# A change to a kernel

A Trainium2 kernel in raw Bass. Each change is traced through the code before it is run; then its result is given, and at the end why.

## The inputs

From the reference program:

~~~python
D_MODEL = 2048
BATCH = 1
SEQ = 256
DEPTH = 1
N_MIXERS = 3
PLE_DIM = 256
NORM_EPS = 1e-6
NEG_INF = -1e30
TINY = 1e-30
Q_BLOCK = 128
N_BUCKETS = 32
BUCKET_MAX_DIST = 2048
N_BIAS_HEADS = 16
LRU_WIDTH = D_MODEL
LRU_BLOCKS = 8
LRU_BLOCK_W = LRU_WIDTH // LRU_BLOCKS
CONV_W = 4
LRU_C = 8.0
DIL_PATTERNS = ((128, 1), (512, 4), (2048, 16))
N_DIL = len(DIL_PATTERNS)
DIL_HEADS = 16
DIL_HEAD_DIM = 64
DIL_WIDTH = DIL_HEADS * DIL_HEAD_DIM
DIL_IN_COLS = N_DIL * 3 * DIL_WIDTH + DIL_WIDTH
NSA_HEADS = 16
NSA_KV_GROUPS = 4
NSA_REP = NSA_HEADS // NSA_KV_GROUPS
NSA_HEAD_DIM = 128
NSA_WIDTH = NSA_HEADS * NSA_HEAD_DIM
NSA_KV_WIDTH = NSA_KV_GROUPS * NSA_HEAD_DIM
CMP_BLOCK = 32
CMP_STRIDE = 16
CMP_HIDDEN = 512
SEL_BLOCK = 64
SEL_TOPK = 16
WIN = 512
SEL_QCHUNK = 16
FORCE_BONUS = 1e4
NSA_SPLITS = (NSA_WIDTH,) + (NSA_KV_WIDTH,) * 6 + (3 * NSA_HEADS, NSA_WIDTH)
NSA_IN_COLS = sum(NSA_SPLITS)
N_BRANCHES = 3
POOL_WINDOWS = (2, 4, 8, 16)
N_POOL_GROUPS = 4
def setup_inputs(seed=0):
    out = dict(first_inputs(seed))
    for name, value in second_inputs(seed + 1).items():
        if name != "x":
            out[name + "_2"] = value
    return out
def setup_inputs(seed=0):
    import zlib
    import numpy as np
    out = dict(_drawn_inputs(seed))
    spreads = {}
    factors = {'a_b_r': 32.078, 'a_b_i': 8.0, 'pool_scale_2': 3.157, 'rel_bias_2': 2.752}
    for name, (base, spread) in spreads.items():
        noise = np.random.default_rng([zlib.crc32(name.encode()), seed]).standard_normal(out[name].shape)
        drawn = base * np.exp(spread * noise) if base else spread * noise
        out[name] = jnp.asarray(drawn.astype(out[name].dtype))
    for name, factor in factors.items():
        out[name] = (out[name] * factor).astype(out[name].dtype)
    return out
~~~

## The kernel

This version passes the check below. Parts that the changes do not touch are left out, as marked.

~~~python
from contextlib import ExitStack
import numpy as np
import concourse.bass as bass
from concourse import mybir
F32 = mybir.dt.float32
F32R = mybir.dt.float32r
BF16 = mybir.dt.bfloat16
ALU = mybir.AluOpType
ACT = mybir.ActivationFunctionType
AX_X = mybir.AxisListType.X
P = 128
T = 256
D = 2048
KT = D // P
# ... lines 15 to 41 left out
N_SPLIT = 4
# ... lines 43 to 75 left out
class Queue:
# ... lines 77 to 80 left out
    def put(self, make, after=(), signal=True):
        if signal:
            self.count += 1
        self.items.append((make, [t for t in after if t is not None], (self.done, 1) if signal else None))
        return (self.done, self.count) if signal else None
    def put_dma(self, make, sem, after=()):
        sem[1] += 16
        self.items.append((make, [t for t in after if t is not None], (sem[0], 16)))
        return (sem[0], sem[1])
    def play(self, engine):
        seen = {}
        for make, after, inc in self.items:
            for sem, value in after:
                if seen.get(sem.name, 0) < value:
                    engine.wait_ge(sem, value)
                    seen[sem.name] = value
            if make is None:
# ... lines 98 to 103 left out
        self.src = src
# ... lines 105 to 108 left out
def build(nc, x_in, p_in, vec_in, cst_in, ahead_in, onehot_in, table_in, rev_dram,
          ple_proj, ple_gate, a_in, a_r, a_i, a_out, w_in, w_tail, pool_w, w_branch, w_gate, w_out, w_up, w_down,
          gain3_in, out):
    with ExitStack() as ctx:
# ... lines 113 to 132 left out
        tmp = [fixed(f"tmp{i}", [P, 2 * T]) for i in range(4)]
# ... lines 134 to 137 left out
        squares = fixed("squares", [P, 2 * T])
# ... lines 139 to 148 left out
        def pair(name, kts, offset, offset_lo=None):
            lo_at = offset + kts * T * 4 if offset_lo is None else offset_lo
            return at(name + "_hi", [P, kts, T], F32R, offset), at(name + "_lo", [P, kts, T], F32R, lo_at)
        u1_hi, u1_lo = pair("u1", KT, region_a)
        g_hi, g_lo = pair("g", KT, region_b)
        h_hi, h_lo = pair("h", KT, region_a)
        u2_hi, u2_lo = pair("u2", KT, region_b)
        b_hi, b_lo = pair("b", 2 * HALF // P, region_a)
        mix_hi, mix_lo = pair("mix", KT, region_a)
        u3_hi, u3_lo = pair("u3", KT, region_b)
# ... lines 159 to 166 left out
        xc = at("xc", [P, 4, T], F32, o + 2048)
        xc_hi, xc_lo = pair("xc", 4, o + 6144)
# ... lines 169 to 191 left out
        gates = at("gates", [P, 4, T], F32, o + 14336)
        gain3_row = at("gain3_row", [P, D], F32, region_c + MLP // 2 // P * T * 4)
        pool_u = at("pool_u", [P, 4, T], F32, y_base)
        conv_z = at("conv_z", [P, 4, T], F32, y_base)
        d_lo = at("d_lo", [P, 4, T], F32R, y_base + 4096)
        conv_y = at("conv_y", [P, 4, T], F32, y_base + 4096)
        conv_u = at("conv_u", [P, 4, T], F32, y_base + 8192)
# ... lines 199 to 204 stand in the diff
        tensor = Queue(sem("tensor_done"))
        stage_in = [[sem(f"stage_in{i}"), 0] for i in range(N_STAGE)]
        second_half_in = [sem("second_half_in"), 0]
        vec_loaded = [sem("vec_loaded"), 0]
        cst_loaded = [sem("cst_loaded"), 0]
        x_in_sem = [[sem(f"x_in{i}"), 0] for i in range(KT // 2)]
        late_in = [sem("late_in"), 0]
# ... lines 212 to 214 left out
        def act(out, in_, func, after=(), bias=None, scale=None, accum=None):
            kw = {}
            if bias is not None:
                kw["bias"] = bias
            if scale is not None:
                kw["scale"] = scale
            if accum is not None:
                kw["accum_out"] = accum
            return scalar.put(lambda e: e.activation(out, in_, func, **kw), after)
        def tt(out, a, b, op, after=()):
            return vector.put(lambda e: e.tensor_tensor(out, a, b, op), after)
        def ts(out, a, s1, s2, op0, op1, after=()):
            if s2 is None:
                return vector.put(lambda e: e.tensor_scalar(out, a, s1, None, op0), after)
            return vector.put(lambda e: e.tensor_scalar(out, a, s1, s2, op0, op1), after)
        def stt(out, a, s, b, op0, op1, after=()):
            return vector.put(lambda e: e.scalar_tensor_tensor(out=out, in0=a, scalar=s, in1=b, op0=op0, op1=op1), after)
        def vec_do(make, after=()):
            return vector.put(make, after)
        def mm(out, lhs, rhs, start, stop, after=(), signal=False):
# ... lines 235 to 242 left out
        def split(hi, lo, src, after=()):
            t_hi = act(hi, src, ACT.Copy, after)
            return tt(lo, src, as32(hi), ALU.subtract, [t_hi])
        def split_later(hi, lo, src, after, then):
            t_hi = act(hi, src, ACT.Copy, after)
            soon(1, lambda: then(tt(lo, src, as32(hi), ALU.subtract, [t_hi])))
        tiles = []
# ... lines 250 to 255 left out
        def soon(delay, fn):
            if delay == 0:
                fn()
            else:
                job(now[0] + delay, fn)
        def job(step, fn):
            jobs.setdefault(step, []).append(fn)
        def load_tile(n):
            slot = n % N_STAGE
            before = [split_done[n - N_STAGE]] if n >= N_STAGE else []
            ks, cols, src = tiles[n].ks, tiles[n].cols, tiles[n].src
            halves = [slice(0, ks // 2), slice(ks // 2, ks)] if n == 0 else [slice(0, ks)]
            dst = stage[:, slot, 0:cols].rearrange("p (k n) -> p k n", k=ks)
            tiles[n].landed = []
            for i, half in enumerate(halves):
                tiles[n].landed.append(sp_q.put_dma(lambda e, half=half: e.dma_start(dst[:, half, :], src[:, half, :]),
                                                    stage_in[slot] if i == 0 else second_half_in, before))
        def split_tile(n):
            slot, buf, cols = n % N_STAGE, n % N_SPLIT, tiles[n].cols
            free = [tile_done[n - N_SPLIT]] if n >= N_SPLIT else []
            halves = [(0, cols // 2), (cols // 2, cols)] if n == 0 else [(0, cols)]
            for landed, (a, b) in zip(tiles[n].landed, halves):
                src = stage[:, slot, a:b]
                hi = w_hi[:, buf, a:b]
                t_hi = act(hi, src, ACT.Copy, [landed] + free)
                split_done[n] = tt(w_lo[:, buf, a:b], src, as32(hi), ALU.subtract, [t_hi])
                first_half_split.setdefault(n, split_done[n])
            if n + N_STAGE < len(tiles):
                load_tile(n + N_STAGE)
        def multiply_tile(n):
            buf = n % N_SPLIT
            tile = tiles[n]
            products = tile.products(w_hi[:, buf, :], w_lo[:, buf, :])
            half = len(products) // 2
            for i, (out_, lhs, rhs, start, stop) in enumerate(products):
                after = []
                if i == 0:
                    after = [first_half_split[n]] + tile.needs(0)
                elif i == half:
                    after = [split_done[n]] + tile.needs(1)
                if i == half - 1:
                    half_done[0] = mm(out_, lhs, rhs, start, stop, after, signal=True)
# ... lines 298 to 304 stand in the diff
            per = WCOLS // CHUNK
            for i in range(0, kts, per):
                src = w[i * P:(i + per) * P, c0:c0 + CHUNK].rearrange("(k p) n -> p k n", p=P)
                def products(hi, lo, i=i):
                    got = []
                    order = [(dk, j) for dk in range(per) for j in range(CHUNK // P)]
                    if i + per == kts:
                        order.sort(key=lambda o: o[1])
                    for dk, j in order:
                        kt = i + dk
                        c = dk * CHUNK + j * P
                        o_ = acc[s][j // 2][:, j % 2, :]
                        wh, wl = hi[:, c:c + P], lo[:, c:c + P]
                        xh, xl = act_hi[:, k0 + kt, :], act_lo[:, k0 + kt, :]
                        got += [(o_, wh, xh, kt == 0 and j % 2 == 0, False), (o_, wh, xl, False, False),
# ... lines 320 to 335 stand in the diff
            for n, tile in enumerate(t_ for pair_ in zip(a, b) for t_ in pair_):
# ... lines 337 to 344 stand in the diff
                got = []
                for b in range(2):
                    for e in range(2):
                        for kk in range(2):
                            kt = 2 * b + kk
                            c = kt * 256 + e * P
                            o_ = banks[b][:, e, :]
                            wh, wl = hi[:, c:c + P], lo[:, c:c + P]
                            got += [(o_, wh, act_hi[:, kt, :], kk == 0 and e == 0, False),
                                    (o_, wh, act_lo[:, kt, :], False, False),
                                    (o_, wl, act_hi[:, kt, :], False, kk == 1)]
                return got
            tiles.append(Tile(src, 4, WCOLS, products, needs))
# ... lines 358 to 363 stand in the diff
        def flat(ap):
            return ap.rearrange("p k t -> p (k t)")
        def both(rstd):
            return rstd[:, :].unsqueeze(1).broadcast_to([P, 2, T])
        def square_sums(bank, parts, after, first=True, last=True):
            todo = [(part, t_) for part in parts for t_ in range(TOK_TILES)]
            for i, (part, t_) in enumerate(todo):
                t = mm(misc[bank][:, T + t_:T + t_ + 1], part[:, t_ * P:(t_ + 1) * P], ones[:, 0:1],
                       first and i == 0, last and i >= len(todo) - TOK_TILES, list(after) + [misc_free[bank]],
                       signal=i == len(todo) - 1)
            return t
        def rms_columns(bank, after):
            t = act(rstd_col[:, :], misc[bank][:, T:T + TOK_TILES], ACT.Sqrt, after, bias=c_of("eps"), scale=1.0 / D)
            t = vec_do(lambda e: e.reciprocal(rstd_col[:, :], rstd_col[:, :]), [t])
            return tt(rstd_diag[:, :, :], c_of("ident").unsqueeze(1).broadcast_to([P, TOK_TILES, P]),
                      rstd_col[:, :].unsqueeze(2).broadcast_to([P, TOK_TILES, P]), ALU.mult, [t])
        def rms_row(bank, after):
            return mm(misc[bank][:, 0:T], ones[:, :], flat(rstd_diag[:, :, :]), True, True, after, signal=True)
        def plan_rms_u(key, sums, readers):
            def columns():
                state["diag"] = rms_columns(0, [state["sums"]])
            def row():
                t = rms_row(0, [state["diag"]])
                state[key] = misc_free[0] = act(rstd_u[:, :], misc[0][:, 0:T], ACT.Copy, [t] + readers())
            def summed():
                state["sums"] = sums()
            summed()
            soon(1, columns)
            soon(2, row)
        def load_sqrt():
            act(dummy[:, :], c_of("eps"), ACT.Sqrt, [(cst_loaded[0], 16)])
        def gained_split(kt, gain, hi, lo, after, ready, delay):
            got = [act(hi[:, kt + d, :], x[:, kt + d, :], ACT.Copy, after, scale=v_of(gain, kt + d)) for d in range(2)]
            def lows():
                for d in range(2):
                    ready[kt + d] = stt(lo[:, kt + d, :], x[:, kt + d, :], v_of(gain, kt + d),
                                        as32(hi[:, kt + d, :]), ALU.mult, ALU.subtract, [got[d]])
            soon(delay, lows)
# ... lines 402 to 404 left out
        t_ones = vec_do(lambda e: e.memset(ones[:, :], 1.0))
        act(dummy[:, :], ones[:, 0:1], ACT.Copy, [t_ones])
        t_xb_pad = vec_do(lambda e: e.memset(xb[:, :, 0:CONV_W - 1], 0.0))
        def softplus(step):
            lam = vec[:, VEC["lam"][0]:VEC["lam"][0] + KT]
            e_, z_, z2_, s_ = (sp[:, i, :] for i in range(4))
            def argument():
                t = act(e_, lam, ACT.Abs, [t_vec])
                t = act(e_, e_, ACT.Exp, [t], scale=-1.0)
                t = ts(z_, e_, 2.0, None, ALU.add, None, [t])
                t = vec_do(lambda e: e.reciprocal(z2_, z_), [t])
                t = tt(z_, z2_, e_, ALU.mult, [t])
                tt(z2_, z_, z_, ALU.mult, [t])
                state["series"] = vec_do(lambda e: e.memset(s_, 1.0 / 17), [])
            def term(odd):
                t = tt(s_, s_, z2_, ALU.mult, [state["series"]])
                state["series"] = ts(s_, s_, 1.0 / odd, None, ALU.add, None, [t])
            def result():
                t = tt(s_, s_, z_, ALU.mult, [state["series"]])
                t = ts(e_, lam, -1.0, 0.0, ALU.mult, ALU.max, [t])
                t = stt(z_, s_, 2.0, e_, ALU.mult, ALU.add, [t])
                t = ts(decay, z_, LRU_C, None, ALU.mult, None, [t])
                state["decay"] = ts(neg_decay, z_, -LRU_C, None, ALU.mult, None, [t])
            job(step, argument)
            odds = range(15, 0, -2)
            for n, odd in enumerate(odds):
                job(step + 1 + n, lambda odd=odd: term(odd))
            job(step + 1 + len(odds), result)
# ... lines 433 to 439 stand in the diff
            gained_split(2 * j, "norm_pre", u1_hi, u1_lo, [(x_in_sem[j][0], 16), t_vec], u1_ready, 0)
        def first_squares(j):
            b = tmp[j % 4]
            t = act(b[:, :], flat(x[:, 2 * j:2 * j + 2, :]), ACT.Square, [(x_in_sem[j][0], 16)] + tmp_free[j % 4])
            if j == 0:
                sq["t"] = vec_do(lambda e: e.tensor_copy(squares[:, :], b[:, :]), [t])
            else:
                sq["t"] = tt(squares[:, :], squares[:, :], b[:, :], ALU.add, [t, sq["t"]])
            tmp_free[j % 4] = [sq["t"]]
        def first_rms():
            plan_rms_u("rstd0", lambda: square_sums(0, all_squares(), [sq["t"], t_ones, (cst_loaded[0], 16)]), list)
        for j in range((AHEAD + 1) // 2, KT // 2):
            job(2 * j - AHEAD, lambda j=j: first_gain(j))
        for j in range(KT // 2):
            job(j + 3, lambda j=j: first_squares(j))
        job(11, first_rms)
        softplus(16)
        xc_ready, h_ready, xb_free = {}, {}, {}
        def xb_epilogue(c):
            def go(s):
                got = [tt(xb[:, 2 * b:2 * b + 2, CONV_W - 1:], acc[s][b][:, :, :], both(rstd_u), ALU.mult,
                          [tile_done[-1], state["rstd0"], t_xb_pad] + xb_free.get(c - 1, [])) for b in range(2)]
                evacuated(s, got)
                state["xb", c] = got
                if c == 0:
                    plan_conv(0, 1)
            return go
        def plan_conv(c, delay):
            for n in range(4):
# ... lines 469 to 477 stand in the diff
                for j in js:
                    kt = 4 * c + j
                    w_ = v_of("a_conv_w", kt * CONV_W + i)
                    if i == 0:
                        state["conv", j] = act(xc[:, j, :], xb[:, j, 0:T], ACT.Identity,
                                               [state["xb", c][j // 2], state.get("xc_free")],
                                               bias=v_of("a_conv_b", kt), scale=w_)
                    else:
                        state["conv", j] = stt(xc[:, j, :], xb[:, j, i:i + T], w_, xc[:, j, :], ALU.mult, ALU.add,
                                               [state["conv", j]])
            xb_free[c] = [state["conv", js[-1]]]
        def recurrence_gate(buf, w, name, key, n, c):
            def go():
                got = [act(buf[:, j, :], banks[j // 2][:, j % 2, :], ACT.Sigmoid,
                           [tile_done[-1]] + h_ready.get(c - 1, []), bias=v_of(name, 4 * c + j)) for j in range(4)]
                misc_free[n] = misc_free[n + 1] = got[3]
                state[key] = got[3]
                if key == "i":
                    state["xc_read"] = tile_done[-1]
                    plan_scan(c)
            banks = [misc[n + b][:, :].rearrange("p (k t) -> p k t", k=2) for b in range(2)]
            block_tile(w, 2 * c, banks, xc_hi, xc_lo, lambda half: [xc_ready[c], misc_free[n], misc_free[n + 1]], go)
        def plan_scan(c):
# ... lines 501 to 504 left out
            def tanhs():
                for j in range(4):
                    state["a"] = act(t_buf[:, j, :], r_buf[:, j, :], ACT.Tanh, [state["xc_read"]],
                                     scale=decay[:, 4 * c + j:4 * c + j + 1])
            def ones_less_squares():
                r_, a_, t_ = (flat(b_[:, :, :]) for b_ in (r_buf, a_buf, t_buf))
                t = tt(r_, a_, a_, ALU.mult, [state["a"]])
                state["m"] = stt(r_, r_, 1.0, t_, ALU.add, ALU.mult, [t])
            def inputs():
                state["xc_free"] = tt(flat(i_buf[:, :, :]), flat(i_buf[:, :, :]), flat(xc[:, :, :]), ALU.mult,
                                      [state["i"]])
                state["root"] = act(flat(t_buf[:, :, :]), flat(r_buf[:, :, :]), ACT.Sqrt, [state["m"]])
            def scans():
                t = tt(flat(i_buf[:, :, :]), flat(i_buf[:, :, :]), flat(t_buf[:, :, :]), ALU.mult,
                       [state["root"], state["xc_free"]])
                state["t_buf_free"] = t
                for j in range(4):
                    t_h = vec_do(lambda e, j=j: e.tensor_tensor_scan(hs[:, 4 * c + j, :], a_buf[:, j, :],
                                                                     i_buf[:, j, :], 0.0, ALU.mult, ALU.add), [t])
                h_ready[c] = [t_h]
            for n, fn in enumerate((decays, tanhs, ones_less_squares, inputs, scans)):
                soon(n + 1, fn)
            if c < 3:
                plan_conv(c + 1, 6)
            for b in range(2):
                soon((11 if c < 3 else 6) + b, lambda b=b: gated(2 * c + b))
        y_ready = {}
        def gate_epilogue(c):
            def go(s):
                ys = [y[:, 4 * c + 2 * b:4 * c + 2 * b + 2, :] for b in range(2)]
                got = [tt(ys[b], acc[s][b][:, :, :], both(rstd_u), ALU.mult, [tile_done[-1], state["rstd0"]])
# ... lines 536 to 540 left out
                soon(1, silus)
            return go
        def gated(n):
            j, b = 2 * n, 2 + n % 2
            t = tt(tmp[b][:, :], flat(hs[:, j:j + 2, :]), flat(y[:, j:j + 2, :]), ALU.mult,
                   [state["silu", n // 2]] + h_ready[n // 2] + tmp_free[b])
            def done(t):
                tmp_free[b] = [t]
                y_ready[n] = t
            split_later(flat(g_hi[:, j:j + 2, :]), flat(g_lo[:, j:j + 2, :]), tmp[b][:, :], [t], done)
        def xb_chunk(c):
            chunk(a_in, c * CHUNK, u1_hi, u1_lo, ready_u, xb_epilogue(c), KT)
        def ri_chunk(c):
            recurrence_gate(r_buf, a_r, "b_r", "r", 0, c)
            recurrence_gate(i_buf, a_i, "b_i", "i", 2, c)
        def g_chunk(c):
            chunk(a_in, D + c * CHUNK, u1_hi, u1_lo, ready_u, gate_epilogue(c), KT)
        chunk_pair((a_in, 0, u1_hi, u1_lo, ready_u, xb_epilogue(0), KT),
                   (a_in, D, u1_hi, u1_lo, ready_u, gate_epilogue(0), KT))
        for c in range(1, 4):
            xb_chunk(c)
# ... lines 562 to 573 stand in the diff
        def y_gained(s, b, c, gain, after):
            for d in range(2):
                kt = 4 * c + 2 * b + d
                t = act(y[:, kt, :], acc[s][b][:, d, :], ACT.Copy, after, scale=v_of(gain, kt))
            return t
        def y_epilogue(c, gain):
            def go(s):
                got = []
                for b in range(2):
                    y_gained(s, b, c, gain, [tile_done[-1], y_ready.get(KT // 2 - 1)])
                    got.append(add_squares(flat(acc[s][b][:, :, :]), [], c == 0 and b == 0))
                evacuated(s, got)
            return go
        def y_last(gain, then):
            def go(s):
                t_banks = [half_done[0], tile_done[-1]]
                t_sum = square_sums(1, all_squares(), [sq["t"]], True, False)
                for b in range(2):
                    n = 2 + b
                    t = act(tmp[n][:, :], flat(acc[s][b][:, :, :]), ACT.Square, [t_banks[b]] + tmp_free[n])
                    t_sum = square_sums(1, [tmp[n][:, 0:T], tmp[n][:, T:2 * T]], [t], False, b == 1)
                    tmp_free[n] = [t_sum]
                sq["t"] = t_sum
# ... lines 597 to 602 left out
        def residual_pair(j, t_rstd, after=()):
            b = tmp[j % 2]
            row = misc[1][:, 0:T].unsqueeze(1).broadcast_to([P, 2, T])
            t = tt(b[:, :].rearrange("p (k t) -> p k t", k=2), y[:, 2 * j:2 * j + 2, :], row, ALU.mult,
                   [t_rstd] + list(after) + tmp_free[j % 2])
            misc_free[1] = t
            t = tt(flat(x[:, 2 * j:2 * j + 2, :]), flat(x[:, 2 * j:2 * j + 2, :]), b[:, :], ALU.add, [t])
            tmp_free[j % 2] = [t]
# ... lines 611 to 615 left out
        def split_p():
            state["p"] = split(flat(p_hi[:, :, :]), flat(p_lo[:, :, :]), p32[:, :], [state["p32"]])
        chunk_pair((a_out, 0, g_hi, g_lo, ready_g, y_epilogue(0, "norm_post"), KT),
                   (a_out, CHUNK, g_hi, g_lo, ready_g, y_epilogue(1, "norm_post"), KT),
                   (3, lambda: ri_chunk(3)))
        job(len(tiles), load_p)
        job(len(tiles) + 3, split_p)
        job(len(tiles) + 4, load_sqrt)
        chunk(a_out, 2 * CHUNK, g_hi, g_lo, ready_g, y_epilogue(2, "norm_post"), KT)
        p_in_sem = [sem("p_in"), 0]
        pp_ready = {}
        h_split = {}
# ... lines 628 to 634 stand in the diff
                got = [act(flat(pp[:, 4 * c + 2 * b:4 * c + 2 * b + 2, :]), flat(acc[s][b][:, :, :]), ACT.Copy,
                           [tile_done[-1]]) for b in range(2)]
                evacuated(s, got)
                pp_ready[c] = got[1]
# ... lines 639 to 646 stand in the diff
            return [h_split[kt // 2]]
        u2_ready = {}
        def ple_epilogue(c):
            def go(s):
                gs = [flat(y[:, 4 * c + 2 * b:4 * c + 2 * b + 2, :]) for b in range(2)]
                got = [act(gs[b], flat(acc[s][b][:, :, :]), ACT.Sigmoid, [tile_done[-1], h_split[KT // 2 - 1]])
                       for b in range(2)]
                evacuated(s, got)
                def finish_x(b):
# ... lines 656 to 658 left out
                    t = tt(xs, xs, gs[b], ALU.add, [t])
                    state["x", b] = t
                def split_x(b):
                    j = 4 * c + 2 * b
                    gained_split(j, "gain0", u2_hi, u2_lo, [state["x", b]], u2_ready, 1)
                def square_x(b):
                    j = 4 * c + 2 * b
                    add_squares(flat(x[:, j:j + 2, :]), [state["x", b]], c == 0 and b == 0)
                for n, (fn, b) in enumerate(((finish_x, 0), (finish_x, 1), (split_x, 0), (split_x, 1), (square_x, 0),
                                             (square_x, 1))):
                    soon(n + 1, lambda fn=fn, b=b: fn(b))
                if c == 3:
                    soon(7, norm2)
            return go
        def norm2():
            plan_rms_u("rstd2", lambda: square_sums(0, all_squares(), [sq["t"]]), lambda: [state["rstd_u_read"]])
        ple = [(ple_gate, c * CHUNK, h_hi, h_lo, ready_h, ple_epilogue(c), KT) for c in range(4)]
        chunk_pair(*ple[:2])
        for c in range(2, 4):
            chunk(*ple[c])
# ... lines 679 to 684 left out
        def bias_rev():
            t = mm(misc[1][0:HEADS, 0:REV], table[:, :], onehot[:, :], True, True, [state["late"], misc_free[1]],
                   signal=True)
            t = act(rev[:, :], misc[1][0:HEADS, 0:REV], ACT.Copy, [t])
            misc_free[1] = t
# ... lines 690 to 693 left out
        def tail_chunk(epilogue):
            s = chunk_no[0] % 2
            chunk_no[0] += 1
            per = KT // 2
            for k0 in range(0, KT, per):
                src = w_tail[:, k0:k0 + per, :]
                def products(hi, lo, k0=k0):
                    got = []
                    for dk in range(per):
                        kt = k0 + dk
                        c = slice(dk * TAIL, (dk + 1) * TAIL)
                        o_ = acc[s][0][0:TAIL, 0, :]
# ... lines 706 to 709 left out
                def needs(half, k0=k0):
                    return (list(bank_free[s]) if k0 == 0 else []) + [t for d in range(per) for t in ready_u2(k0 + d)]
                tiles.append(Tile(src, per, per * TAIL, products, needs))
            job(len(tiles) - 1, lambda: epilogue(s))
        def tail_epilogue(s):
            kiwi = tmp[3][:, 0:T]
            t = tt(kiwi[0:TAIL, :], acc[s][0][0:TAIL, 0, :], rstd_u[0:TAIL, :], ALU.mult,
                   [tile_done[-1], state["rstd2"]] + tmp_free[3])
            evacuated(s, [t])
            def spread():
                t1 = mm(misc[1][:, 0:T], cst[0:IDX_DIM, CST["twice"][0]:CST["twice"][0] + P], kiwi[0:IDX_DIM, :],
                        True, True, [t, misc_free[1]], signal=True)
                for t_ in range(TOK_TILES):
                    t2 = mm(misc[2][:, t_ * IDX_HEADS:(t_ + 1) * IDX_HEADS], kiwi[0:TAIL, t_ * P:(t_ + 1) * P],
                            cst[0:TAIL, IDX_DIM:TAIL], True, True, [t, misc_free[2]], signal=True)
                tmp_free[3] = [t2]
                state["ki"] = misc_free[1] = act(ki[:, :], misc[1][:, 0:T], ACT.Copy, [t1])
                state["wi"] = misc_free[2] = act(wi[:, :, :].rearrange("p t h -> p (t h)"),
                                                 misc[2][:, 0:TOK_TILES * IDX_HEADS], ACT.Copy, [t2],
                                                 scale=IDX_HEADS ** -0.5)
            soon(1, spread)
        def copy_epilogue(dst, j0, key, scale=1.0):
            def go(s):
                got = [stt(dst[:, j0 + 2 * b:j0 + 2 * b + 2, :], acc[s][b][:, :, :], scale, both(rstd_u), ALU.mult,
# ... lines 734 to 737 left out
        def kv_chunk():
            s = chunk_no[0] % 2
            chunk_no[0] += 1
            for i in range(0, KT, 2):
                src = w_in[i * P:(i + 2) * P, C_KV:C_KV + CHUNK].rearrange("(k p) n -> p k n", p=P)
                def products(hi, lo, i=i):
                    got = []
                    for dk in range(2):
                        kt = i + dk
                        xh, xl = u2_hi[:, kt, :], u2_lo[:, kt, :]
                        for j in range(KV_HEADS):
                            c = dk * CHUNK + j * HD
                            o_ = acc[s][0][:, j, :]
# ... lines 751 to 753 left out
                        for t_ in range(TOK_TILES):
                            c = dk * CHUNK + KV_HEADS * HD
                            o_ = acc[s][1][:, t_, :]
# ... lines 757 to 761 left out
                tiles.append(Tile(src, 2, WCOLS, products,
                                  lambda half, i=i: (list(bank_free[s]) if i == 0 else []) + ready_u2(i + half)))
            def epilogue(s=s):
                t1 = tt(k[:, :, :], acc[s][0][:, :, :], both(rstd_u), ALU.mult, [tile_done[-1]])
                for t_ in range(TOK_TILES):
                    t2 = act(v[:, t_, :], acc[s][1][:, t_, :], ACT.Copy, [tile_done[-1], state["rstd2"]],
                             scale=rstd_col[:, t_:t_ + 1])
                evacuated(s, [t1, t2])
                state["k"], state["v"] = t1, t2
# ... lines 771 to 997 left out
        def cgate_epilogue(c):
            def go(s):
                got = []
                for b in range(2):
                    z_ = conv_z[:, 2 * b:2 * b + 2, :]
                    got.append(tt(z_, acc[s][b][:, :, :], both(rstd_u), ALU.mult,
# ... lines 1004 to 1007 left out
                soon(1, lambda: conv2(c, (0, 1), t))
                soon(2, lambda: conv2(c, (2, 3), t))
            return go
        def conv2(c, js, t_z):
            toks = {}
            for back in range(CONV2_W):
                for j in js:
# ... lines 1015 to 1018 left out
                    else:
                        toks[j] = stt(conv_y[:, j, back:], conv_z[:, j, 0:T - back], w_, conv_y[:, j, back:],
                                      ALU.mult, ALU.add, [toks[j]])
            state["conv_y"] = toks[js[-1]]
        def bgate_epilogue(c):
            def go(s):
                got = []
                for b in range(2):
                    bb = tmp[b]
                    got.append(tt(bb[:, :].rearrange("p (k t) -> p k t", k=2), acc[s][b][:, :, :], both(rstd_u),
                                  ALU.mult, [tile_done[-1]] + tmp_free[b]))
                def gated(b):
                    bb = tmp[b]
# ... lines 1032 to 1034 left out
                    t = split(flat(b_hi[:, kt:kt + 2, :]), flat(b_lo[:, kt:kt + 2, :]), bb[:, :], [t])
                    tmp_free[b] = [t]
                    b_ready[kt // 2] = t
                    mix["y_free"] = t
                soon(1, lambda: gated(0))
                soon(2, lambda: gated(1))
                evacuated(s, got)
            return go
        def uconv1(s):
            got = [tt(conv_u[:, 2 * b:2 * b + 2, :], acc[s][b][:, :, :], both(rstd_u), ALU.mult,
# ... lines 1045 to 1047 left out
        mix = {}
        def gate_chunk(n, c):
            def go(s):
                got = [tt(gates[:, 2 * b:2 * b + 2, :], acc[s][b][:, :, :], both(rstd_u), ALU.mult,
                          [tile_done[-1], mix.get("gates_free")]) for b in range(2)]
                evacuated(s, got)
                def sigmoids():
                    for j in range(4):
                        t = act(gates[:, j, :], gates[:, j, :], ACT.Sigmoid, [got[j // 2]],
                                bias=v_of("b_gate", n * KT + 4 * c + j))
                    mix["gates"] = t
                soon(1, sigmoids)
            chunk(w_gate, n * D + c * CHUNK, u2_hi, u2_lo, ready_u2, go, KT)
        def up_chunk(n, c, hi, lo, k0, ready):
            def go(s):
                got = []
                for b in range(2):
                    j = 4 * c + 2 * b
                    g = flat(gates[:, 2 * b:2 * b + 2, :])
                    ys = flat(y[:, j:j + 2, :])
                    if n == 0:
                        got.append(tt(ys, flat(acc[s][b][:, :, :]), g, ALU.mult,
                                      [tile_done[-1], mix["gates"], mix["y_free"]]))
                        continue
                    bb = tmp[b]
                    got.append(tt(bb[:, :], flat(acc[s][b][:, :, :]), g, ALU.mult,
                                  [tile_done[-1], mix["gates"]] + tmp_free[b]))
                    t = tt(ys, ys, bb[:, :], ALU.add, [got[b]])
                    tmp_free[b] = [t]
                    if n == 2:
                        split_later(flat(mix_hi[:, j:j + 2, :]), flat(mix_lo[:, j:j + 2, :]), ys, [t],
                                    lambda t, b=b: mix.__setitem__(("mixed", 2 * c + b), t))
                evacuated(s, got)
                mix["gates_free"] = got[1]
            chunk(w_branch[n], c * CHUNK, hi, lo, ready, go, HALF // P, k0=k0)
        gate_chunk(0, 0)
        pool_out_chunk(1)
        for c in range(2):
            if c == 1:
                chunk(w_in, C_UCONV + CHUNK, u2_hi, u2_lo, ready_u2, uconv1, KT)
            chunk(w_in, C_CGATE + c * CHUNK, u2_hi, u2_lo, ready_u2, cgate_epilogue(c), KT)
            chunk(w_in, C_BGATE + c * CHUNK, u2_hi, u2_lo, ready_u2, bgate_epilogue(c), KT)
# ... lines 1090 to 1098 left out
        attn_needed = len(tiles) - 4 * 4 - 3 * 8
        assert attn_step + GAP * n_units + 8 < attn_needed
        def ready_mix(kt):
            return [mix["mixed", kt // 2]]
        for c in range(3):
            chunk(w_out, c * CHUNK, mix_hi, mix_lo, ready_mix, y_epilogue(c, "gain1"), KT)
            if c == 1:
                job(len(tiles) - 1, load_sqrt)
        u3_ready, x_final = {}, {}
        def after_out(t_rstd):
# ... lines 1109 to 1133 stand in the diff
        gain_row_in = [sem("gain_row_in"), 0]
# ... lines 1135 to 1141 stand in the diff
            n0 = 2 * (c % 2)
            buf = tmp[n0:n0 + 2]
            def go(s):
                got = []
                for b in range(2):
                    got.append(stt(buf[b][:, :].rearrange("p (k t) -> p k t", k=2), acc[s][b][:, :, :], 0.0,
                                   both(rstd_u), ALU.max, ALU.mult, [tile_done[-1], state["rstd3"]] + tmp_free[n0 + b]))
                evacuated(s, got)
                low_of = {}
                def hidden():
                    for b in range(2):
                        j = 4 * c + 2 * b
                        t = act(buf[b][:, :], buf[b][:, :], ACT.Square, [got[b]])
                        low_of[b] = act(flat(hid_hi[:, j:j + 2, :]), buf[b][:, :], ACT.Copy, [t])
                def lows():
                    for b in range(2):
# ... lines 1158 to 1160 left out
                        tmp_free[n0 + b] = [t]
                        hid_ready[j // 2] = t
                soon(1, hidden)
                soon(2, lows)
            return go
        def turn_x(j):
            bank = 2 + j % 2
            for d in range(2):
                for t_ in range(TOK_TILES):
                    n = d * TOK_TILES + t_
                    t = tensor.put(lambda e, d=d, t_=t_, n=n: e.transpose(
                        misc[bank][:, n * P:(n + 1) * P], x[:, 2 * j + d, t_ * P:(t_ + 1) * P], c_of("ident")),
                        [misc_free[bank], u3_ready[KT - 1]], n == 3)
            def back():
                state["x_turned"] = misc_free[bank] = act(flat(x[:, 2 * j:2 * j + 2, :]), misc[bank][:, :],
                                                          ACT.Copy, [t])
            soon(1, back)
# ... lines 1178 to 1180 left out
        def down_chunk(half, c):
            s = chunk_no[0] % 2
            chunk_no[0] += 1
            rows = w_down[half * (MLP // 2):(half + 1) * (MLP // 2), :]
            per = WCOLS // CHUNK
            for i in range(0, hidden_kt, per):
                src = rows[i * P:(i + per) * P, c * CHUNK:(c + 1) * CHUNK].rearrange("(k p) n -> p k n", p=P)
                def products(hi, lo, i=i):
# ... lines 1189 to 1192 left out
                    for dk, t_ in order:
                        kt = i + dk
                        o_ = flat(acc[s][t_][:, :, :])
# ... lines 1196 to 1201 left out
                def needs(half, i=i):
                    return (list(bank_free[s]) if i == half == 0 else []) + \
                        [t for dk in range(per) for t in [hid_ready[(i + dk) // 2]]]
                tiles.append(Tile(src, per, WCOLS, products, needs))
            job(len(tiles) - 1, lambda: (down_epilogue if half == 0 else last_epilogue if c == 3 else
                                         sum_epilogue)(s, c))
        def down_epilogue(s, c):
            got = [act(y_tok(t_, c), flat(acc[s][t_][:, :, :]), ACT.Copy, [tile_done[-1], misc_free[1]])
                   for t_ in range(TOK_TILES)]
            evacuated(s, got)
            mix["half0", c] = got[1]
        def add_half(s, t_, c, after):
            return tt(y_tok(t_, c), flat(acc[s][t_][:, :, :]), y_tok(t_, c), ALU.add, [after, mix["half0", c]])
        def token_squares(t_, c, after):
            t = act(tmp[2 + t_][:, :], y_tok(t_, c), ACT.Square, [after] + tmp_free[2 + t_],
                    accum=chunk_sums[:, c, t_:t_ + 1])
            tmp_free[2 + t_] = [t]
# ... lines 1219 to 1222 left out
        def sum_epilogue(s, c):
            got = [add_half(s, t_, c, tile_done[-1]) for t_ in range(TOK_TILES)]
            evacuated(s, got)
            def squares_and_gain(t_):
                t = token_squares(t_, c, got[t_])
                soon(2, lambda: gain_row_times(y_tok(t_, c), t_, c, t))
                mix["squares", c, t_] = t
            for t_ in range(TOK_TILES):
                soon(t_ + 1, lambda t_=t_: squares_and_gain(t_))
            def add_up():
                t = tt(chunk_sums[:, 0, :], chunk_sums[:, 0, :], chunk_sums[:, 1, :], ALU.add,
                       [mix["squares", 2, 1]])
                t = tt(chunk_sums[:, 0, :], chunk_sums[:, 0, :], chunk_sums[:, 2, :], ALU.add, [t])
                mix["mean"] = ts(chunk_sums[:, 0, :], chunk_sums[:, 0, :], 1.0 / D, EPS, ALU.mult, ALU.add, [t])
            if c == 2:
                soon(5, add_up)
        def last_epilogue(s, c):
            rstd, scaled = {}, {}
            def complete(t_):
                t = add_half(s, t_, c, half_done[0] if t_ == 0 else tile_done[-1])
                t_sq = token_squares(t_, c, t)
                rstd[t_] = act(rstd_col[:, t_:t_ + 1], chunk_sums[:, c, t_:t_ + 1], ACT.Sqrt, [t_sq, mix["mean"]],
                               bias=chunk_sums[:, 0, t_:t_ + 1], scale=1.0 / D)
                scaled[t_] = gain_row_times(tmp[t_][:, :], t_, c, t)
            def invert(t_):
                col = rstd_col[:, t_:t_ + 1]
                rstd[t_] = vec_do(lambda e: e.reciprocal(col, col), [rstd[t_]])
            def finish(t_, c_):
                ys = (tmp[t_][:, :] if c_ == c else y_tok(t_, c_)).rearrange("p (k f) -> p k f", k=4)
                xs = x[:, 4 * c_:4 * c_ + 4, t_ * P:(t_ + 1) * P]
                t = stt(ys, ys, rstd_col[:, t_:t_ + 1], xs, ALU.mult, ALU.add, [rstd[t_], scaled[t_], state["x_turned"]])
# ... lines 1254 to 1256 left out
            invert(0)
            finish(0, 0)
            complete(1)
            finish(0, 1)
            finish(0, 2)
            invert(1)
            finish(0, 3)
# ... lines 1264 to 1276 stand in the diff
                    job(len(tiles) + 2 * j - 2 * KT, lambda j=j: turn_x(j))
            for c in range(4):
                down_chunk(half, c)
                if (half, c) == (1, 1):
                    job(len(tiles), load_sqrt)
        for n in range(0, N_STAGE, 2):
            load_x(n // 2)
# ... lines 1284 to 1293 left out
        while step < len(tiles) or any(s_ >= step for s_ in jobs):
            if step + AHEAD < len(tiles):
                split_tile(step + AHEAD)
            if step < len(tiles):
# ... lines 1298 to 1315 left out
def kernel(**inputs):
# ... lines 1317 to 1320 left out
    get = {k_: _np.asarray(v_) for k_, v_ in inputs.items()}
# ... lines 1322 to 1326 left out
    gains = get["norm_gains_2"][0]
    parts = {
        "norm_pre": get["norm_pre"][0], "norm_post": get["norm_post"][0],
        "gain0": gains[0], "gain1": gains[1], "gain2": gains[2],
        "a_conv_w": get["a_conv_w"][0], "a_conv_b": get["a_conv_b"][0],
        "b_r": get["a_b_r"][0].reshape(-1), "b_i": get["a_b_i"][0].reshape(-1), "lam": get["a_lam"][0],
        "pool_scale": get["pool_scale_2"][0], "conv_w": get["conv_w_2"][0],
    }
    packed = [columns(parts[name]) for name, _ in VEC_SIZES[:-1]]
    packed.append(get["b_gate_2"][0].reshape(3, KT, P).transpose(2, 0, 1).reshape(P, -1))
    cst, ahead, onehot = shape_constants()
    w_in = get["w_in_2"][0]
    tail = w_in[:, C_KI:]
    arrays = {
        "x": features(get["x"][0]), "p": features(get["p"][0, 0]).reshape(P, -1),
        "vec": _np.concatenate(packed, axis=1), "cst": cst, "ahead": ahead, "onehot": onehot,
        "table": get["rel_bias_2"],
        "ple_proj": get["ple_w_proj"][0], "ple_gate": get["ple_w_gate"][0], "a_in": get["a_w_in"][0],
        "a_r": get["a_w_r"][0], "a_i": get["a_w_i"][0], "a_out": get["a_w_out"][0], "w_in": w_in,
        "w_tail": tail.reshape(KT, P, TAIL).transpose(1, 0, 2), "pool_w": get["pool_w_2"][0],
        "w_branch": get["w_branch_2"][0], "w_gate": get["w_gate_2"][0], "w_out": get["w_out_2"][0],
        "w_up": get["w_up_2"][0], "w_down": get["w_down_2"][0],
# ... lines 1349 to 1362 left out
~~~

## The check

Each version is built for the chip and then run in the instruction-level simulator with its race detector on. The run must end, and the outputs must be finite and agree with the reference within bounds. A version can fail by a data race, a semaphore race, a deadlock, NaN or inf, wrong values, a read of memory that it has not written, or a refusal by the build. The simulator fills memory that was never written with NaN and refuses most reads of bytes that still belong to an earlier tile.

## Change 1, to the kernel above

~~~diff
--- before.py
+++ after.py
@@ -199,6 +199,7 @@
         d_hi = at("d_hi", [P, 4, T], F32R, y_base + 12288)
         acc = [[ctx.enter_context(nc.psum_tensor(f"acc{s}{b}", [P, 2, T], F32)) for b in range(2)] for s in range(2)]
         misc = [ctx.enter_context(nc.psum_tensor(f"misc{i}", [P, 2 * T], F32)) for i in range(4)]
+        acc.append([misc[n][:, :].rearrange("p (k t) -> p k t", k=2) for n in (2, 3)])
         sp_q = Queue(None)
         scalar = Queue(sem("scalar_done"))
         vector = Queue(sem("vector_done"))
@@ -298,7 +299,7 @@
                 else:
                     token = mm(out_, lhs, rhs, start, stop, after, signal=i == len(products) - 1)
             tile_done.append(token)
-        bank_free = [[], []]
+        bank_free = [[], [], []]
         chunk_no = [0]
         def chunk_tiles(s, w, c0, act_hi, act_lo, ready, kts, k0=0):
             got_tiles = []
@@ -320,16 +321,18 @@
                                 (o_, wl, xh, False, kt == kts - 1)]
                     return got
                 def needs(half, i=i):
-                    return (list(bank_free[s]) if i == half == 0 else []) + \
+                    free = bank_free[s] + (misc_free[2:4] if s == 2 else [])
+                    return (free if i == half == 0 else []) + \
                         [t for dk in range(per) if i + per == kts or dk == half for t in ready(k0 + i + dk)]
                 got_tiles.append(Tile(src, per, WCOLS, products, needs))
             return got_tiles
-        def chunk(w, c0, act_hi, act_lo, ready, epilogue, kts, k0=0):
-            s = chunk_no[0] % 2
-            chunk_no[0] += 1
+        def chunk(w, c0, act_hi, act_lo, ready, epilogue, kts, k0=0, s=None, delay=0):
+            if s is None:
+                s = chunk_no[0] % 2
+                chunk_no[0] += 1
             tiles.extend(chunk_tiles(s, w, c0, act_hi, act_lo, ready, kts, k0))
-            job(len(tiles) - 1, lambda: epilogue(s))
-        def chunk_pair(first, second, between=None):
+            job(len(tiles) - 1 + delay, lambda: epilogue(s))
+        def chunk_pair(first, second, between=None, delay=0):
             sets = (chunk_no[0] % 2, (chunk_no[0] + 1) % 2)
             chunk_no[0] += 2
             a, b = (chunk_tiles(s, *q_[:5], q_[6]) for s, q_ in zip(sets, (first, second)))
@@ -337,8 +340,8 @@
                 if between and n == between[0]:
                     between[1]()
                 tiles.append(tile)
-            job(len(tiles) - 2, lambda: first[5](sets[0]))
-            job(len(tiles) - 1, lambda: second[5](sets[1]))
+            job(len(tiles) - 2 + delay, lambda: first[5](sets[0]))
+            job(len(tiles) - 1 + delay, lambda: second[5](sets[1]))
         def block_tile(w, n0, banks, act_hi, act_lo, needs, epilogue):
             src = w[n0:n0 + 2].rearrange("b (k p) d -> p (b k) d", p=P)
             def products(hi, lo):
@@ -358,6 +361,8 @@
             job(len(tiles) - 1, epilogue)
         def evacuated(s, tokens):
             bank_free[s] = list(tokens)
+            if s == 2:
+                misc_free[2] = misc_free[3] = tokens[-1]
         norm = {}
         misc_free = [None] * 4
         tmp_free = [[] for _ in range(4)]
@@ -433,7 +438,7 @@
         decay, neg_decay = sp[:, 2, :], sp[:, 3, :]
         u1_ready = {}
         state = {}
-        sq = {"t": None}
+        sq = {"t": None, "n": 2}
         def ready_u(kt):
             return [u1_ready[kt]]
         def first_gain(j):
@@ -469,9 +474,8 @@
                 js, taps = ((0, 1), (2, 3))[n // 2], ((0, 1), (2, 3))[n % 2]
                 soon(delay + n, lambda js=js, taps=taps: conv(c, js, taps))
             def conv_split():
-                split_later(flat(xc_hi[:, :, :]), flat(xc_lo[:, :, :]), flat(xc[:, :, :]),
-                            xb_free[c] + [state.get("xc_read"), state.get("t_buf_free")],
-                            lambda t: xc_ready.__setitem__(c, t))
+                xc_ready[c] = split(flat(xc_hi[:, :, :]), flat(xc_lo[:, :, :]), flat(xc[:, :, :]),
+                                    xb_free[c] + [state.get("xc_read"), state.get("t_buf_free")])
             soon(delay + 4, conv_split)
         def conv(c, js, taps):
             for i in taps:
@@ -562,12 +566,13 @@
             ri_chunk(c - 1)
             g_chunk(c)
         def add_squares(src, after, first):
-            t = act(tmp[2][:, :], src, ACT.Square, list(after) + tmp_free[2])
+            n = sq["n"] = 5 - sq["n"]
+            t = act(tmp[n][:, :], src, ACT.Square, list(after) + tmp_free[n])
             if first:
-                sq["t"] = vec_do(lambda e: e.tensor_copy(squares[:, :], tmp[2][:, :]), [t, sq["t"]])
+                sq["t"] = vec_do(lambda e: e.tensor_copy(squares[:, :], tmp[n][:, :]), [t, sq["t"]])
             else:
-                sq["t"] = tt(squares[:, :], squares[:, :], tmp[2][:, :], ALU.add, [t, sq["t"]])
-            tmp_free[2] = [sq["t"]]
+                sq["t"] = tt(squares[:, :], squares[:, :], tmp[n][:, :], ALU.add, [t, sq["t"]])
+            tmp_free[n] = [sq["t"]]
             return t
         def all_squares():
             return [squares[:, 0:T], squares[:, T:2 * T]]
@@ -628,7 +633,7 @@
         def after_a_out(t_rstd):
             state["rstd1"] = t_rstd
             for j in range(KT // 2):
-                soon((3 * j + 1) // 2, lambda j=j: residual1(j))
+                soon(2 * j, lambda j=j: residual1(j))
         chunk(a_out, 3 * CHUNK, g_hi, g_lo, ready_g, y_last("norm_post", after_a_out), KT)
         def pp_epilogue(c):
             def go(s):
@@ -639,8 +644,8 @@
             return go
         def residual1(j):
             t = residual_pair(j, state["rstd1"], [state["y"]] if j >= 6 else [])
-            split_later(flat(h_hi[:, 2 * j:2 * j + 2, :]), flat(h_lo[:, 2 * j:2 * j + 2, :]),
-                        flat(x[:, 2 * j:2 * j + 2, :]), [t], lambda t: h_split.__setitem__(j, t))
+            h_split[j] = split(flat(h_hi[:, 2 * j:2 * j + 2, :]), flat(h_lo[:, 2 * j:2 * j + 2, :]),
+                               flat(x[:, 2 * j:2 * j + 2, :]), [t])
         for c in range(4):
             chunk(ple_proj, c * CHUNK, p_hi, p_lo, lambda kt: [state["p"]], pp_epilogue(c), PLE // P)
         def ready_h(kt):
@@ -1109,25 +1114,10 @@
             state["rstd_y3"] = t_rstd
             soon(15, load_gain_row)
             for j in range(KT // 2):
-                soon(3 * j // 2, lambda j=j: residual3(j))
-                if j < KT // 4:
-                    soon(3 * j // 2 + 2,
-                         lambda j=j: add_squares(flat(x[:, 2 * j:2 * j + 2, :]), [x_final[j]], j == 0))
-                else:
-                    soon(3 * j // 2 + 1, lambda j=j: late_squares(j))
-        def late_squares(j):
-            n = 2 + j % 2
-            t = act(tmp[n][:, :], flat(x[:, 2 * j:2 * j + 2, :]), ACT.Square, [x_final[j]] + tmp_free[n])
-            def sums():
-                return square_sums(0, [tmp[n][:, 0:T], tmp[n][:, T:2 * T]], [t], False, j == KT // 2 - 1)
-            def add_up():
-                if j == KT // 4:
-                    square_sums(0, all_squares(), [sq["t"]], True, False)
-                tmp_free[n] = [sums()]
-            if j < KT // 2 - 1:
-                soon(2, add_up)
-            else:
-                soon(1, lambda: plan_rms_u("rstd3", sums, lambda: [mix["gates"]]))
+                soon(max(2 * j - 1, 0), lambda j=j: residual3(j))
+                soon(min(2 * j + 8, j + 11), lambda j=j: add_squares(flat(x[:, 2 * j:2 * j + 2, :]), [x_final[j]], j == 0))
+            soon(KT + 3, lambda: plan_rms_u("rstd3", lambda: square_sums(0, all_squares(), [sq["t"]]),
+                                            lambda: [mix["gates"]]))
         def load_gain_row():
             state["gain3_row"] = scalar.put_dma(lambda e: e.dma_start(gain3_row[:, :], gain3_in.broadcast_to([P, D])),
                                                 gain_row_in, [tile_done[-1]])
@@ -1135,7 +1125,7 @@
         def residual3(j):
             t = residual_pair(j, state["rstd_y3"], [state["y"]] if j >= 6 else [])
             x_final[j] = t
-            gained_split(2 * j, "gain2", u3_hi, u3_lo, [t], u3_ready, min(j, 1))
+            gained_split(2 * j, "gain2", u3_hi, u3_lo, [t], u3_ready, 0)
         chunk(w_out, 3 * CHUNK, mix_hi, mix_lo, ready_mix, y_last("gain1", after_out), KT)
         hid_ready = {}
         def up_epilogue(c):
@@ -1264,13 +1254,15 @@
             for c_ in range(4):
                 finish(1, c_)
             sp_q.items.append((None, [(out_done[0], out_done[1])], None))
+        NORM_DELAY = 7
         hidden_kt = MLP // 2 // P
         for half in range(2):
             ups = [(w_up, half * (MLP // 2) + c * CHUNK, u3_hi, u3_lo, lambda kt: [u3_ready[kt]],
                     up_epilogue(c), KT) for c in range(MLP // 2 // CHUNK)]
             if half == 0:
-                chunk_pair(*ups[:2])
-            for c in range(2 if half == 0 else 0, len(ups)):
+                chunk_pair(*ups[:2], delay=NORM_DELAY)
+                chunk(*ups[2], s=2, delay=1)
+            for c in range(3 if half == 0 else 0, len(ups)):
                 chunk(*ups[c])
             if half == 0:
                 for j in range(KT // 2):
~~~

### Trace

1. The hunks, in order.
 - `acc.append(...)`: a third accumulator set, as views of `misc[2]` and `misc[3]`.
 - `bank_free` gains an entry. `needs` adds `misc_free[2:4]` for `s == 2`.
 - `chunk` and `chunk_pair` take `delay`; `chunk` also takes `s`.
 - `evacuated` sets `misc_free[2]` and `misc_free[3]` for set 2.
 - `sq` gains `"n"`; `add_squares` alternates `tmp[3]`/`tmp[2]`.
 - `conv_split` and `residual1` split at once; `residual1` runs at `2 * j`.
 - `after_out`: new times for `residual3` and `add_squares`, one sum for rstd3, `late_squares` gone, `gained_split` delay 0.
 - Up projections: the pair delayed by 7, `ups[2]` on set 2 with delay 1, the loop from 3.

2. Set 2 as an operand. `misc[n]` is `[P, 2 * T]` F32, 512 words, one 2 KiB bank. The view is `[P, 2, T]`, indexed `acc[s][j // 2][:, j % 2, :]`. Start is `kt == 0 and j % 2 == 0`, so one start per bank. The second half's first product finds clear bits and overwrites, as the Trainium skill's PSUM page describes for groups in disjoint columns. VectorE reads one PSUM tensor in `up_epilogue`, plus `both(rstd_u)` from SBUF. Legal.

3. Step numbers. `kv_chunk` gives 2 * CHUNK = WCOLS, so `per` = 2 and a KT chunk has 8 tiles. Let L be the first up tile. The pair fills L..L+15, `ups[2]` L+16..L+23, and `ups[3]` starts at L+24. Epilogues: L+14+7 = L+21, L+15+7 = L+22, L+23+1 = L+24.

4. Does `ups[3]` reuse a set that has not been evacuated? It takes set `chunk_no % 2`, the pair's first. `needs` is evaluated when tile L+24 is emitted, and `evacuated` ran at L+21. `ups[4]` at L+32 finds the second set evacuated at L+22. The delayed epilogues wait on `tile_done[-1]`, a later tile than their own; matmuls complete in program order, so the wait only gets stronger.

5. Is rstd3 recorded before L+21? Let A be the step at which `after_out` runs; the lines that call it are left out.
 - Before: `late_squares(7)` at A+11, `plan_rms_u` at A+12, row at A+14, against the epilogue at L+14.
 - After: plan at A+19, columns A+20, row A+21, against L+21. The same margin.
 - `u3_ready[0]` was set at A and used by tile L, so A comes before tile L's emission in both versions.

6. `u3_ready[2j]` against tile L+2j. New times are A, A+1, A+3, ..., A+13; old were A, A+2, A+4, A+5, A+7, ..., A+11. Each j needs only to be before L+2j, and A+2j-1 satisfies that wherever A precedes L. No missing key.

7. `add_squares` runs at A+8, 10, 12, 14, 15, 16, 17, 18. `x_final[7]` is set at A+13, before A+18. The first is a `tensor_copy` waiting on `sq["t"]`, which `y_last` set to `t_sum`, so the PE read of `squares` is over. The later adds chain through `sq["t"]`, and the sum at A+19 waits on the last. Its start is at i == 0 and its stop on the last two; the old partial-group calls are gone completely.

8. Does the alternation of `tmp[2]` and `tmp[3]` race with a user that posts `tmp_free` late?
 - `gated` writes `tmp[2 + n % 2]` and posts only one step later. In the a_out pair starting at N, the i tile is N+4, `gated(7)` N+11 and its post N+12; `y_epilogue(0)` comes at N+16.
 - `tail_epilogue` posts `tmp_free[3]` one step late. It needs rstd2, planned after the last `square_x`, so no square falls in the gap.
 - `y_last` uses `[t_banks[b]] + tmp_free[n]` for both buffers.
 - The closure reads local `n`, fixed per call. Users in lines 771 to 997 are left out.

9. `up_epilogue` buffers. c = 0 uses `tmp[0:2]` at L+21, `hidden` L+22, `lows` L+23 posting `tmp_free`. c = 2 uses the same pair at L+24, one step after the post. A delay of 0 on `ups[2]` would have put it at L+23, alongside the post. c = 1 uses `tmp[2:4]` at L+22, posting at L+24; c = 3 comes at L+31. The last `add_squares`, around L+17, posts before L+22. This closes narrowly but on every trip.

10. `residual1` and `h_split`. Let M be the first `ple_proj` tile. Four one-tile chunks follow (kts = 2), so tile M+4+2j needs `h_split[j]`, now set at A1+2j. Before, j = 0 was set at A1+1 and was in time for M+4; A1+2j therefore precedes M+4+2j for all j. `ple_epilogue` still waits `h_split[KT // 2 - 1]`, the last vector subtract, before it writes `y`. `j >= 6` reads `state["y"]` later than before.

11. `conv_split`: the ScalarE copy has the same waits, gathered at the same step. The subtract waits on `t_hi` and is only emitted earlier. `xc_ready[c]` appears earlier, harmless for its reader.

12. Who else touches `misc[2]` and `misc[3]` during L+16..L+24? `turn_x` writes `misc[2 + j % 2]` at `len(tiles) + 2 * j - 2 * KT`. With C up chunks it starts at L+8C-32. MLP is on a left-out line. The passing version needed `u3_ready[15]` (A+11) there, so C is at least 6. At C = 8 it starts at L+32, after the evacuation, and waits on `misc_free[bank]`, which set 2's `evacuated` updated. At C = 6 it would start at L+16, inside the accumulation, and overwrite it. The printed lines do not fix C; four times D gives 8192 and C = 8, so this stays a possible fault only.

13. Could emission order give a cycle? Every wait names a token already emitted when the waiter is emitted, including tile L+16 on `misc_free[2:4]`. No queue waits on a later item.

14. Late WAR checks. `rstd_u` is rewritten after `mix["gates"]`, as before. The next `y` writer, `down_epilogue`, waits `misc_free[1]`, which `residual3(7)` set. `back()` overwrites x on ScalarE; if C = 8 it comes after the ScalarE Sqrt at A+20, which waits on the sum at A+19, and that sum waits on the last `sq["t"]`, so the squares' reads of x are over.

15. Weighing: the riskiest access is the `ups[2]` accumulation in `misc[2]`/`misc[3]`. Its entry is closed by `misc_free[2:4]` in `needs`, its exit by `misc_free[2] = misc_free[3] = tokens[-1]`, given that `turn_x` starts at L+32. The schedule offsets keep the old margin for rstd3. The forecast is a pass, with the unseen MLP as the remaining doubt.

Verdict before the run: it passes the check (chance of passing: 83 in 100).

### Result

The version passed the check.

## Why change 1 passed

A near version failed with a data race:

~~~text
RaceCondition: Single-core race (core 0)
READ(tmp0_58) without proper synchronization with prior op WRITE(tmp0_58) which is DVE instruction #1039, but this READ is only synchronized with DVE instructions through #1034.
Prior Instruction I-6251 : DVE TensorScalarPtr wait:S[tensor_done]>=944 out=[dt.float32@tmp0_58_set:[[512, 128], [1, 512]]] in=[dt.float32@misc2_set:[[512, 128], [1, 512]], 0, dt.float32@rstd_u_62_set:[[256, 128], [0, 2], [1, 256]]] op0=AluOpType.max reverse0=False op1=AluOpType.mult reverse1=False apply_transpose=False is_tensor_scalar_addr=False is_scalar_tensor_tensor=True is_tensor_tensor_scan=False negate_second_output=False  update:S[vector_done]++1
[cut]
~~~

From that version to this one:

~~~diff
--- before.py
+++ after.py
@@ -327,10 +327,10 @@
                 got_tiles.append(Tile(src, per, WCOLS, products, needs))
             return got_tiles
-        def chunk(w, c0, act_hi, act_lo, ready, epilogue, kts, k0=0, s=None):
+        def chunk(w, c0, act_hi, act_lo, ready, epilogue, kts, k0=0, s=None, delay=0):
             if s is None:
                 s = chunk_no[0] % 2
                 chunk_no[0] += 1
             tiles.extend(chunk_tiles(s, w, c0, act_hi, act_lo, ready, kts, k0))
-            job(len(tiles) - 1, lambda: epilogue(s))
+            job(len(tiles) - 1 + delay, lambda: epilogue(s))
         def chunk_pair(first, second, between=None, delay=0):
             sets = (chunk_no[0] % 2, (chunk_no[0] + 1) % 2)
@@ -1262,5 +1262,5 @@
             if half == 0:
                 chunk_pair(*ups[:2], delay=NORM_DELAY)
-                chunk(*ups[2], s=2)
+                chunk(*ups[2], s=2, delay=1)
             for c in range(3 if half == 0 else 0, len(ups)):
                 chunk(*ups[c])
~~~

The tightest place is the reuse of `tmp[0:2]` by up chunk 2. `n0 = 2 * (c % 2)` gives chunks 0 and 2 the same buffers. With L the first up tile, chunk 0's epilogue runs at L+21, `hidden` at L+22 and `lows` at L+23, where `tmp_free[n0 + b] = [t]` is recorded.

`tmp_free` is a Python list read when the writer is emitted, so a writer emitted before that assignment gets no wait on those readers. `chunk(*ups[2], s=2, delay=1)` puts chunk 2's epilogue at L+24, after it.

The near version lacked this `delay`. Its epilogue ran at L+23 and had been queued by `job` at construction, ahead of the `lows` queued at L+21. Its write is the printed I-6251: max then multiply, from `misc2` and `rstd_u` into `tmp0`, with only `S[tensor_done]>=944`. The reader is not named; likely it is chunk 0's read in `lows`, synchronized only through DVE #1034, not #1039.

That chunk 0 read would come after chunk 2's data had been put in the buffer, so on a chip the low part would likely be wrong too (not run). The rule, no unsynchronized read after a write, comes from the message; the stale list comes from the code.

The trace in hindsight. The forecast was right. Step 9 decided it: it puts chunk 2 at L+24, one step after the post, and says that a delay of 0 would land at L+23 "alongside the post", which is the near version's fault. It did not add that the epilogue comes first within that step.

Step 12 rests on a guess: MLP is on left-out lines and C = 8 was assumed. The pass argues against C = 6, where `turn_x` would start at L+16 inside the `misc[2]` accumulation, but it does not fix C. Steps 5 and 6 rest on the unprinted call of `after_out`; step 8 left the users of `tmp` in left-out lines open. The pass shows no race there in the simulator.

To carry over. When an epilogue is delayed and a later one shares its scratch buffer, compare the step at which the later writer is emitted with the step at which the earlier user records its free token, including the queue order within one step.
